# A change to a kernel

A Trainium2 kernel in Tile. Each change is traced through the code before it is run; then its result is given, and at the end why.

## The inputs

From the reference program:

~~~python
D_MODEL = 1024
BATCH = 1
SEQ = 1024
DEPTH = 1
D_MIX = D_MODEL
ATTN_HEADS = 8
ATTN_HEAD_DIM = 64
ATTN_WIDTH = ATTN_HEADS * ATTN_HEAD_DIM
MLSTM_HEADS = 4
MLSTM_HEAD_DIM = 128
MLSTM_WIDTH = MLSTM_HEADS * MLSTM_HEAD_DIM
DILATED_PATTERNS = ((128, 1), (512, 4), (2048, 16))
ATTN_BLOCK = 128
ROPE_THETA = 500000.0
ROPE_DIM = ATTN_HEAD_DIM // 4
CONV_WIDTH = 4
MLSTM_CHUNK = 64
D_FF = 4 * D_MODEL
PLE_DIM = 256
RMS_EPS = 1e-6
IN_PROJ_WIDTH = 3 * ATTN_WIDTH + 4 * MLSTM_WIDTH + 2 * MLSTM_HEADS
kernel_name = "hymba_dilated_attn_mlstm_block"
_first_inputs = setup_inputs
~~~

The reference program's inputs, by name, type and shape:

~~~text
x: float32 [1, 1024, 1024]
p: float32 [1, 1, 1024, 256]
norm_mix_g: float32 [1, 1024]
w_in: float32 [1, 1024, 3592]
conv_w: float32 [1, 4, 1024]
conv_b: float32 [1, 1024]
gate_b: float32 [1, 8]
mlstm_norm_g: float32 [1, 512]
w_out: float32 [1, 1024, 1024]
norm_mlp_g: float32 [1, 1024]
w_up: float32 [1, 1024, 4096]
w_down: float32 [1, 4096, 1024]
norm_ple_g: float32 [1, 1024]
w_ple_gate: float32 [1, 1024, 1024]
w_ple: float32 [1, 256, 1024]
final_norm_g: float32 [1024]
~~~

## The kernel

This version passes the check below.

~~~python
import math
from contextlib import ExitStack
import numpy as np
import concourse.bass as bass
import concourse.tile as tile
from concourse import mybir
from concourse._compat import with_exitstack
F32 = mybir.dt.float32
F32R = mybir.dt.float32r
AF = mybir.ActivationFunctionType
ALU = mybir.AluOpType
PSUM = bass.MemoryType.PSUM
DRAM = bass.MemoryType.DRAM
P = 128
D = 1024
T = 1024
KT = D // P
CH = 512
NCH = T // CH
NB = T // P
AH, AHD = 8, 64
MH, MHD = 4, 128
FF = 4096
PLE = 256
EPS = 1e-6
THETA = 500000.0
PATTERNS = ((128, 1), (512, 4), (2048, 16))
LOW = -1.0e38
C_GMIX, C_GMLP, C_GPLE, C_GFIN = 0, 8, 16, 24
C_CW = 32
C_CB = 64
C_MG = 72
C_GB = 76
NCOL = 80
@with_exitstack
def layer_kernel(ctx, tc, xT, wqk, wv, wgate, wmv, wmqk, wmo, wout, wup, wdown, wpg, wple, pT,
                 cols, cosT, sinT, biasT, identT, maskT, outT):
    nc = tc.nc
    V, S, G, PE = nc.vector, nc.scalar, nc.gpsimd, nc.tensor
    const = ctx.enter_context(tc.tile_pool(name="const", bufs=1))
    act = ctx.enter_context(tc.tile_pool(name="act", bufs=8))
    op = ctx.enter_context(tc.tile_pool(name="op", bufs=16))
    wp = ctx.enter_context(tc.tile_pool(name="wp", bufs=3))
    dram = ctx.enter_context(tc.tile_pool(name="dram", bufs=1, space=DRAM))
    def pair(name, dt=F32R):
        t = act.tile([P, 2, T], dt, name=name, tag="act")
        return t[:, 0], t[:, 1]
    def unit(name, dt=F32R):
        return op.tile([P, T], dt, name=name, tag="op")
    ident = const.tile([P, P], F32, name="ident")
    col = const.tile([P, NCOL], F32, name="col")
    nc.sync.dma_start(col, cols)
    ones = const.tile([P, 1], F32, name="ones")
    V.memset(ones, 1.0)
    mhalf = const.tile([P, NB], F32, name="mhalf")
    V.memset(mhalf, -0.5)
    def load_w(src, name, n=KT * P, eng=V):
        raw = wp.tile([P, KT * P], F32, name=name + "_r", tag="wr", bufs=2)
        nc.sync.dma_start(raw[:, :n], src)
        hi = wp.tile([P, KT * P], F32R, name=name + "_h", tag="wh")
        lo = wp.tile([P, KT * P], F32R, name=name + "_l", tag="wl")
        S.copy(hi[:, :n], raw[:, :n])
        eng.tensor_tensor(lo[:, :n], raw[:, :n], hi.bitcast(F32)[:, :n], op=ALU.subtract)
        return hi, lo
    def split(hl, src, scale=None):
        hi, lo = hl
        if scale is None:
            S.copy(hi, src)
            V.tensor_tensor(lo, src, hi.bitcast(F32), op=ALU.subtract)
        else:
            S.activation(hi, src, AF.Copy, scale=scale)
            V.scalar_tensor_tensor(lo, src, scale, hi.bitcast(F32), op0=ALU.mult, op1=ALU.subtract)
        return hl
    def mm3(ps, wh, wl, xh, xl, start, stop):
        PE.matmul(ps, wh, xh, start=start, stop=False)
        PE.matmul(ps, wh, xl, start=False, stop=False)
        PE.matmul(ps, wl, xh, start=False, stop=stop)
    def proj_chunk(pool, w, acts, evac, name, c, kt_w=P, m=P, off=0):
        wh, wl = w
        n = len(acts)
        ps = pool.tile([P, CH], F32, name=name, tag="mm")
        sl = slice(c * CH, (c + 1) * CH)
        for k in range(n):
            o = off + k * kt_w
            mm3(ps[:m], wh[:, o:o + m], wl[:, o:o + m], acts[k][0][:, sl], acts[k][1][:, sl], k == 0, k == n - 1)
        evac(ps, c, sl)
    def proj(*args, **kw):
        for c in range(NCH):
            proj_chunk(*args, c=c, **kw)
    def col_sum(ps, src, off=0, start=True, stop=True, n=NB):
        for j in range(n):
            PE.matmul(ps[:, off + j:off + j + 1], src[:, j * P:(j + 1) * P], ones, start=start,
                      stop=stop and (start or j == n - 1))
    def bcast_rows(ps, c, n=NB):
        for j in range(n):
            PE.transpose(ps[:, j * P:(j + 1) * P], c[:, j:j + 1].to_broadcast([P, P]), ident)
    def rstd_cols(dst, ssum, tmp):
        V.tensor_scalar(tmp, ssum, 1.0 / D, EPS, op0=ALU.mult, op1=ALU.add)
        G.tensor_tensor(dst, tmp, mhalf, op=ALU.pow)
    mixd = dram.tile([4, P, T], F32, name="mixd")
    qkd = dram.tile([2 * MH, P, T], F32, name="qkd")
    vd = dram.tile([2, P, NB, 256], F32, name="vd")
    sgd = dram.tile([MH, P, T], F32, name="sgd")
    arow = dram.tile([32, T], F32, name="arow")
    mix_scope = ExitStack()
    sm = mix_scope.enter_context(tc.tile_pool(name="sm", bufs=4))
    pmm = mix_scope.enter_context(tc.tile_pool(name="pmm", bufs=3, space=PSUM))
    at_scope = ExitStack()
    mp = at_scope.enter_context(tc.tile_pool(name="mp", bufs=2))
    pss = at_scope.enter_context(tc.tile_pool(name="pss", bufs=1, space=PSUM))
    pst = at_scope.enter_context(tc.tile_pool(name="pst", bufs=2, space=PSUM))
    psa = at_scope.enter_context(tc.tile_pool(name="psa", bufs=1, space=PSUM))
    rstdB = sm.tile([P, T], F32, name="rstdB", bufs=1)
    rcol = sm.tile([P, NB], F32, name="rcol", bufs=1)
    Bcol = sm.tile([P, NB, MH], F32, name="Bcol", bufs=1)
    emm = sm.tile([P, NB, MH], F32, name="emm", bufs=1)
    ghalf = sm.tile([P, MH], F32, name="ghalf", bufs=1)
    def temp(name):
        return mp.tile([P, T], F32, name=name, tag="P", bufs=3)
    def half(name):
        return mp.tile([P, CH + 3], F32, name=name, tag="r2", bufs=4)[:, :CH]
    X = []
    w0 = [load_w(wqk[4 * i], "wqk") for i in range(2)]
    ssum = psa.tile([P, CH], F32, name="ssum", tag="a")
    acc = {}
    for k in range(KT):
        xr = unit("xr", F32)
        nc.sync.dma_start(xr, xT[k])
        X.append(split(pair("x"), xr, col[:, C_GMIX + k:C_GMIX + k + 1]))
        S.activation(xr, xr, AF.Square)
        eng = G if k % 2 else V
        if eng in acc:
            eng.tensor_tensor(acc[eng], acc[eng], xr, op=ALU.add)
        else:
            acc[eng] = xr
    V.tensor_tensor(acc[V], acc[V], acc[G], op=ALU.add)
    col_sum(ssum, acc[V])
    nc.sync.dma_start(ident, identT)
    rtmp = sm.tile([P, NB], F32, name="rtmp", bufs=1)
    rstd_cols(rcol, ssum[:, :NB], rtmp)
    bps = pss.tile([P, T], F32, name="bps", tag="s")
    bcast_rows(bps, rcol)
    S.copy(rstdB, bps)
    S.mul(ghalf, col[:, C_MG:C_MG + MH], 0.5)
    biasS = mp.tile([P, T + P], F32, name="biasS", bufs=1)
    cosS = mp.tile([P, T], F32, name="cosS", bufs=1)
    sinS = mp.tile([P, T], F32, name="sinS", bufs=1)
    nc.sync.dma_start(cosS, cosT)
    nc.sync.dma_start(sinS, sinT)
    nc.sync.dma_start(biasS, biasT)
    V.tensor_tensor(cosS, cosS, rstdB, op=ALU.mult)
    V.tensor_tensor(sinS, sinS, rstdB, op=ALU.mult)
    R = 32
    def gates():
        graw, g1, g2, g3 = [unit("g", F32) for _ in range(4)]
        def ev(ps, c, sl):
            V.tensor_tensor(graw[:2 * R, sl], ps[:2 * R], rstdB[:2 * R, sl], op=ALU.mult)
        proj(pmm, load_w(wgate, "gw", KT * 64, G), X, ev, "g", kt_w=64, m=64)
        gb = col[:, C_GB:C_GB + 1]
        fr, t1, m, A, ir = g1[:R], g2[:R], g2[:R], g3[:R], graw[:R]
        S.activation(fr, graw[R:2 * R], AF.Identity, bias=gb[R:2 * R])
        S.activation(ir, ir, AF.Identity, bias=gb[:R])
        V.scalar_tensor_tensor(t1, fr, -1.0, fr, op0=ALU.mult, op1=ALU.max)
        S.activation(t1, t1, AF.Exp, scale=-1.0)
        S.activation(t1, t1, AF.Ln, bias=1.0)
        V.scalar_tensor_tensor(fr, fr, 0.0, t1, op0=ALU.min, op1=ALU.subtract)
        V.tensor_tensor_scan(m, fr, ir, 0.0, op0=ALU.add, op1=ALU.max)
        V.tensor_tensor(ir, ir, m, op=ALU.subtract)
        V.tensor_tensor(fr[:, 1:], fr[:, 1:], m[:, :T - 1], op=ALU.add)
        V.tensor_tensor(fr, fr, m, op=ALU.subtract)
        mk = temp("mk")[:R]
        nc.sync.dma_start(mk, maskT)
        V.tensor_tensor(fr, fr, mk, op=ALU.mult)
        V.tensor_tensor_scan(A, mk, fr, 0.0, op0=ALU.mult, op1=ALU.add)
        nc.sync.dma_start(arow, A)
        V.tensor_tensor(ir, ir, A, op=ALU.subtract)
        bp = psa.tile([P, CH], F32, name="bp", tag="a")
        for kb in range(NB):
            PE.transpose(bp[:, kb * R:(kb + 1) * R], ir[:, kb * P:(kb + 1) * P], ident[:R, :R])
            PE.transpose(bp[:, 256 + kb * R:256 + (kb + 1) * R], m[:, kb * P:(kb + 1) * P], ident[:R, :R])
        for kb in range(NB):
            S.copy(Bcol[:, kb], bp[:, kb * R + kb:kb * R + R:NB])
        S.activation(emm, bp[:, 256:512].rearrange("p (b h k) -> p b h k", b=NB, h=MH)[:, :, :, 0],
                     AF.Exp, scale=-1.0)
    def values(src, evac, name, eng=G):
        w = [load_w(src[i], name, eng=eng) for i in range(2)]
        for tb in range(NB):
            ps = pmm.tile([P, CH], F32, name=name + "p", tag="mm")
            ts = slice(tb * P, (tb + 1) * P)
            for k in range(KT):
                wh, wl = w[k // 4]
                o = (k % 4) * 256
                mm3(ps[:, :256], X[k][0][:, ts], X[k][1][:, ts], wh[:, o:o + 256], wl[:, o:o + 256],
                    k == 0, k == KT - 1)
            evac(ps, tb)
    def attn_values(hf, eng=G):
        VV = [[unit("vv").rearrange("p (b c) -> p b c", c=256) for _ in range(2)] for _ in range(2)]
        def ev(ps, tb):
            r = rcol[:, tb:tb + 1]
            for i in range(2):
                src = ps[:, i * P:(i + 1) * P].rearrange("p (a c) -> p a c", a=2)
                vv = VV[i][tb // 4][:, tb % 4].rearrange("p (u c) -> p u c", c=64)
                hi, lo = vv[:, 0::3], vv[:, 1:3]
                S.activation(hi, src, AF.Copy, scale=r)
                V.scalar_tensor_tensor(lo, src, r, hi.bitcast(F32), op0=ALU.mult, op1=ALU.subtract)
        values(wv[hf], ev, "av", eng)
        return VV
    def rope(ps, sl):
        q, sh = half("q"), half("sh")
        V.stream_shuffle(sh, ps, [i ^ 8 if i < 16 else i for i in range(32)])
        V.tensor_tensor(q, ps, cosS[:, sl], op=ALU.mult)
        G.tensor_tensor(sh, sh, sinS[:, sl], op=ALU.mult)
        V.tensor_tensor(q, q, sh, op=ALU.add)
        return q
    KSC = -1.0 / math.sqrt(AHD)
    def project_qk(p, w=None):
        QS = [unit("qs") for _ in range(2)]
        KD = [unit("kd") for _ in range(2)]
        KL = unit("kl")
        def ev_q(ps, c, sl):
            q = rope(ps, sl)
            S.copy(QS[0][0:64, sl], q[0:64])
            S.copy(QS[1][64:128, sl], q[64:128])
            V.tensor_tensor(QS[0][64:128, sl], q[0:64], QS[0][0:64, sl].bitcast(F32), op=ALU.subtract)
            V.tensor_tensor(QS[1][0:64, sl], q[64:128], QS[1][64:128, sl].bitcast(F32), op=ALU.subtract)
        def ev_k(ps, c, sl):
            q = rope(ps, sl)
            for a in range(2):
                for b in range(2):
                    S.activation(KD[a][b * 64:(b + 1) * 64, sl], q[a * 64:(a + 1) * 64], AF.Copy, scale=KSC)
            for a in range(2):
                r = slice(a * 64, (a + 1) * 64)
                V.scalar_tensor_tensor(KL[r, sl], q[r], KSC, KD[a][r, sl].bitcast(F32),
                                       op0=ALU.mult, op1=ALU.subtract)
        proj(pmm, w[0] if w else load_w(wqk[p], "wq", eng=G), X, ev_q, "q")
        proj(pmm, w[1] if w else load_w(wqk[4 + p], "wk", eng=G), X, ev_k, "k")
        return QS, KD, KL
    def attention(p, VV, qk):
        QS, KD, KL = qk
        for a in range(2):
            hr = slice(a * 64, (a + 1) * 64)
            lr = slice((1 - a) * 64, (2 - a) * 64)
            for j in range(NB // 2):
                nk = (2 * j + 2) * P
                probs = []
                for i in (2 * j, 2 * j + 1):
                    s = pss.tile([P, T], F32, name="s", tag="s")
                    qs = slice(i * P, (i + 1) * P)
                    for o in range(0, nk, CH):
                        ks = slice(o, min(o + CH, nk))
                        PE.matmul(s[:, ks], QS[a][:, qs], KD[a][:, ks], start=True, stop=False)
                        PE.matmul(s[:, ks], QS[a][hr, qs], KL[hr, ks], start=False, stop=True)
                    pr = temp("pr")
                    mn = sm.tile([P, 1], F32, name="mn")
                    b0 = (NB - 1 - i) * P
                    V.tensor_tensor_reduce(pr[:, :nk], s[:, :nk], biasS[:, b0:b0 + nk], 1.0, -2 * LOW,
                                           op0=ALU.add, op1=ALU.min, accum_out=mn)
                    den = sm.tile([P, 1], F32, name="den")
                    S.activation(pr[:, :nk], pr[:, :nk], AF.Exp, scale=-1.0, bias=mn, accum_out=den)
                    V.reciprocal(den, den)
                    S.activation(pr[:, :nk], pr[:, :nk], AF.Copy, scale=den)
                    probs.append(pr)
                av = psa.tile([P, CH], F32, name="av", tag="a")
                nsb = 2 * j + 2
                for s2 in range(nsb // 2):
                    tp = pst.tile([P, 2, 256], F32, name="tp", tag="t")
                    for u in range(2):
                        sb = slice((2 * s2 + u) * P, (2 * s2 + u + 1) * P)
                        for i in range(2):
                            PE.transpose(tp[:, u, i * P:(i + 1) * P], probs[i][:, sb], ident)
                    ph = mp.tile([P, 2, 256], F32R, name="ph", tag="ph")
                    pl = mp.tile([P, 2, 256], F32R, name="pl", tag="pl")
                    split((ph, pl), tp)
                    for u in range(2):
                        vs = VV[s2 // 2][:, 2 * (s2 % 2) + u, a * P:(a + 1) * P]
                        PE.matmul(av[:, :256], vs, ph[:, u], start=s2 == 0 and u == 0, stop=False)
                        PE.matmul(av[:, :256], vs, pl[:, u], start=False, stop=2 * s2 + u == nsb - 1)
                o = half("o")
                S.copy(o[hr, :256], av[lr, :256])
                V.tensor_tensor(o[hr, :256], o[hr, :256], av[hr, :256], op=ALU.add)
                nc.sync.dma_start(mixd[p, hr, 2 * j * P:(2 * j + 2) * P], o[hr, :256])
    def mvalues(hf, stage):
        st = {}
        def ev(ps, tb):
            if tb % 2 == 0:
                st[0] = stage("v")[:, :CH].rearrange("p (b c) -> p b c", b=2)
            S.activation(st[0][:, tb % 2], ps[:, :256], AF.Copy, scale=rcol[:, tb:tb + 1])
            if tb % 2:
                nc.sync.dma_start(vd[hf, :, tb - 1:tb + 1], st[0])
        values(wmv[hf], ev, "mv")
    def conv_silu(ct, stage):
        w = lambda j: col[:, C_CW + ct * 4 + j:C_CW + ct * 4 + j + 1]
        prev = []
        def ev(ps, c, sl):
            x, y = stage("cx"), stage("cy")[:, :CH]
            V.tensor_tensor(x[:, 3:], ps, rstdB[:, sl], op=ALU.mult)
            if c == 0:
                V.memset(x[:, :3], 0.0)
                prev.append(x)
            else:
                V.tensor_copy(x[:, :3], prev[0][:, CH:])
            V.tensor_scalar(y, x[:, 3:], w(3), col[:, C_CB + ct:C_CB + ct + 1], op0=ALU.mult, op1=ALU.add)
            for j in (2, 1, 0):
                V.scalar_tensor_tensor(y, x[:, j:j + CH], w(j), y, op0=ALU.mult, op1=ALU.add)
            t = stage("ct")[:, :CH]
            S.activation(t, y, AF.Tanh, scale=0.5)
            V.scalar_tensor_tensor(y, t, 1.0, y, op0=ALU.add, op1=ALU.mult)
            nc.sync.dma_start(qkd[ct, :, sl], y)
        proj(pmm, load_w(wmqk[ct], "wm", eng=G), X, ev, "m")
    def out_gate(h, stage):
        def ev(ps, c, sl):
            sg = stage("sg")[:, :CH]
            V.tensor_tensor(sg, ps, rstdB[:, sl], op=ALU.mult)
            S.activation(sg, sg, AF.Tanh, scale=0.5)
            V.tensor_scalar(sg, sg, 1.0, ghalf[:, h:h + 1], op0=ALU.add, op1=ALU.mult)
            nc.sync.dma_start(sgd[h, :, sl], sg)
        proj(pmm, load_w(wmo[h], "wo", eng=G), X, ev, "mo")
    def stage(name):
        return mp.tile([P, CH + 3], F32, name=name, tag="r2", bufs=4)
    qk = project_qk(0, w0)
    gates()
    VV = attn_values(0, V)
    attention(0, VV[0], qk)
    qk = project_qk(1)
    conv_silu(0, stage)
    conv_silu(4, stage)
    attention(1, VV[1], qk)
    qk = project_qk(2)
    VV = attn_values(1)
    conv_silu(1, stage)
    conv_silu(5, stage)
    attention(2, VV[0], qk)
    qk = project_qk(3)
    conv_silu(2, stage)
    conv_silu(6, stage)
    attention(3, VV[1], qk)
    conv_silu(3, stage)
    conv_silu(7, stage)
    at_scope.close()
    psst = mix_scope.enter_context(tc.tile_pool(name="psst", bufs=2, space=PSUM, reuse_waits="tile"))
    psn = mix_scope.enter_context(tc.tile_pool(name="psn", bufs=2, space=PSUM, reuse_waits="tile"))
    psf = mix_scope.enter_context(tc.tile_pool(name="psf", bufs=1, space=PSUM, reuse_waits="tile"))
    cp = mix_scope.enter_context(tc.tile_pool(name="cp", bufs=3, reuse_waits="tile"))
    def half(name, bufs=3):
        return cp.tile([P, CH], F32, name=name, bufs=bufs)
    def stage(name):
        return cp.tile([P, CH], F32, name=name, tag="stage", bufs=2)
    def load_split(src, scale, name, dst):
        r = cp.tile([P, T], F32, name="r", bufs=2)
        nc.sync.dma_start(r, src)
        return split(dst, r, scale)
    def mlstm(h, c, q, k, v, out):
        num = psn.tile([P, CH], F32, name="num", tag="n")
        dsum = half("dsum", 2)
        nkb = (c + 1) * CH // P
        for kb in range(nkb):
            t0 = max(kb * P, c * CH)
            n = (c + 1) * CH - t0
            ts, ks = slice(t0, t0 + n), slice(kb * P, (kb + 1) * P)
            st = psst.tile([P, CH], F32, name="st", tag="st")
            mm3(st[:, :n], k[0][:, ks], k[1][:, ks], q[0][:, ts], q[1][:, ts], True, True)
            w = half("w", 4)
            r = h * NB + kb
            nc.sync.dma_start(w[:, :n], arow[r:r + 1, ts].to_broadcast([P, n]))
            if kb * P >= c * CH:
                G.affine_select(w[:, :P], w[:, :P], pattern=[[1, P]], compare_op=ALU.is_ge,
                                fill=2 * LOW, base=0, channel_multiplier=-1)
            S.activation(w[:, :n], w[:, :n], AF.Exp, bias=Bcol[:, kb, h:h + 1])
            V.tensor_tensor(w[:, :n], w[:, :n], st[:, :n], op=ALU.mult)
            if kb == 0:
                G.tensor_copy(dsum, w)
            else:
                G.tensor_tensor(dsum[:, CH - n:], dsum[:, CH - n:], w[:, :n], op=ALU.add)
            ph = cp.tile([P, CH], F32R, name="mph")
            pl = cp.tile([P, CH], F32R, name="mpl")
            split((ph[:, :n], pl[:, :n]), w[:, :n])
            mm3(num[:, CH - n:], v[0][:, ks], v[1][:, ks], ph[:, :n], pl[:, :n], kb == 0, kb == nkb - 1)
        cl = slice(c * CH, (c + 1) * CH)
        sg = half("sgl")
        nc.sync.dma_start(sg, sgd[h, :, cl])
        sq = stage("sq")
        S.activation(sq, num, AF.Square)
        V.tensor_tensor(sg, sg, num, op=ALU.mult)
        nt = CH // P
        fb = psf.tile([P, CH], F32, name="cs", tag="f")
        col_sum(fb, sq, 0, n=nt)
        col_sum(fb, dsum, nt, n=nt)
        c2 = sm.tile([P, 2 * nt], F32, name="c2", bufs=2)
        V.tensor_copy(c2, fb[:, :2 * nt])
        n2, dn = c2[:, :nt], c2[:, nt:]
        V.scalar_tensor_tensor(dn, dn, -1.0, dn, op0=ALU.mult, op1=ALU.max)
        V.tensor_tensor(dn, dn, emm[:, c * nt:(c + 1) * nt, h], op=ALU.max)
        V.tensor_tensor(dn, dn, dn, op=ALU.mult)
        V.tensor_scalar(n2, n2, 1.0 / MHD, None, op0=ALU.mult)
        V.scalar_tensor_tensor(n2, dn, EPS, n2, op0=ALU.mult, op1=ALU.add)
        V.tensor_scalar(n2, n2, 1e-37, None, op0=ALU.max)
        fcol = sm.tile([P, nt], F32, name="fcol", bufs=2)
        G.tensor_tensor(fcol, n2, mhalf[:, :nt], op=ALU.pow)
        fb = psf.tile([P, CH], F32, name="fb", tag="f")
        bcast_rows(fb, fcol, nt)
        V.tensor_tensor(sg, sg, fb, op=ALU.mult)
        split((out[0][:, cl], out[1][:, cl]), sg)
    def operands(h):
        q = load_split(qkd[h], None, "mq", (unit("mq"), unit("mq")))
        k = load_split(qkd[MH + h], 0.25 / math.sqrt(MHD), "mk", (unit("mk"), unit("mk")))
        vv = (unit("mv"), unit("mv"))
        vr = cp.tile([P, NB, P], F32, name="r", bufs=2)
        nc.sync.dma_start(vr, vd[h // 2, :, :, (h % 2) * P:(h % 2 + 1) * P])
        split(vv, vr.rearrange("p b c -> p (b c)"))
        return q, k, vv
    def add_to(k):
        def ev(ps, c, sl):
            V.tensor_tensor(h[k][:, sl], h[k][:, sl], ps, op=ALU.add)
        return ev
    def out_first(k):
        t = unit("h", F32)
        nc.sync.dma_start(t, xT[k])
        h.append(t)
        proj(pmm, load_w(wout[0, k], "wo", KT // 2 * P), mixa, add_to(k), "o")
    h = []
    mvalues(0, stage)
    out_gate(0, stage)
    out_gate(1, stage)
    mixm = [pair("mixm") for _ in range(MH)]
    mixa = []
    for g in range(2):
        ops = [operands(2 * g + i) for i in range(2)]
        for c in range(NCH):
            for i in range(2):
                mlstm(2 * g + i, c, *ops[i], mixm[2 * g + i])
        if g == 0:
            mvalues(1, stage)
            out_gate(2, stage)
            out_gate(3, stage)
            mixa += [load_split(mixd[p], None, "mixa", pair("mixa")) for p in range(4)]
        for k in range(4):
            out_first(4 * g + k)
    mix_scope.close()
    with ExitStack() as tail:
        tl = tail.enter_context(tc.tile_pool(name="tl", bufs=2, reuse_waits="tile"))
        hid = tail.enter_context(tc.tile_pool(name="hid", bufs=4, reuse_waits="tile"))
        pmm = tail.enter_context(tc.tile_pool(name="pmm2", bufs=6, space=PSUM, reuse_waits="tile"))
        psx = tail.enter_context(tc.tile_pool(name="psx", bufs=1, space=PSUM, reuse_waits="tile"))
        rB = tl.tile([P, T], F32, name="rB", bufs=1)
        def ztile(name):
            return tl.tile([P, T], F32, name=name, tag="z")
        def normed(name, k):
            if k < 4:
                t = hid.tile([P, 2, T], F32R, name=name, tag="hid")
                return t[:, 0], t[:, 1]
            return unit(name), unit(name)
        def ssq(state, src):
            sq = ztile("sq") if state is not None else pair("state", F32)[0]
            S.activation(sq, src, AF.Square)
            if state is None:
                return sq
            V.tensor_tensor(state, state, sq, op=ALU.add)
            return state
        def rstd_rows(state):
            cs = psx.tile([P, T], F32, name="cs2", tag="x")
            col_sum(cs, state)
            a = tl.tile([P, NB], F32, name="ra", tag="ra")
            b = tl.tile([P, NB], F32, name="rb", tag="rb")
            rstd_cols(b, cs[:, :NB], a)
            bp = psx.tile([P, T], F32, name="bp2", tag="x")
            bcast_rows(bp, b)
            S.copy(rB, bp)
        def finish(k, state, gcol):
            state = ssq(state, h[k])
            return state, split(normed("hg", k), h[k], col[:, gcol + k:gcol + k + 1])
        state, hg = None, []
        for k in range(KT):
            proj(pmm, load_w(wout[1, k], "wo", KT // 2 * P), mixm, add_to(k), "o")
            state, o = finish(k, state, C_GMLP)
            hg.append(o)
        rstd_rows(state)
        GR = 4
        NG = FF // P // GR
        state, hp = None, []
        for g in range(NG):
            hidden = []
            for f in range(GR):
                z = ztile("z")
                def ev(ps, c, sl):
                    V.scalar_tensor_tensor(z[:, sl], ps, 0.0, rB[:, sl], op0=ALU.max, op1=ALU.mult)
                proj(pmm, load_w(wup[g * GR + f], "wu"), hg, ev, "u")
                S.activation(z, z, AF.Square)
                hidden.append(split(pair("hidden"), z))
            for k2 in range(KT // 2):
                w = load_w(wdown[g, k2], "wd")
                for i in range(2):
                    k = 2 * k2 + i
                    proj(pmm, w, hidden, add_to(k), "d", off=i * GR * P)
                    if g == NG - 1:
                        state, o = finish(k, state, C_GPLE)
                        hp.append(o)
        rstd_rows(state)
        pp = []
        for k in range(PLE // P):
            pr = ztile("pr2")
            nc.sync.dma_start(pr, pT[k])
            pp.append(split(pair("pp"), pr))
        wpl = []
        for k in range(2):
            pr = ztile("wr2")
            nc.sync.dma_start(pr, wple[k])
            wpl.append(split(pair("wpl"), pr))
        gate = {}
        def ev_gate(k):
            def ev(ps, c, sl):
                ga = ztile("ga")[:, :CH]
                V.tensor_tensor(ga, ps, rB[:, sl], op=ALU.mult)
                S.activation(ga, ga, AF.Tanh, scale=0.5)
                gate[k, c] = ga
            return ev
        def ev_emb(k):
            def ev(ps, c, sl):
                ga = gate[k, c]
                V.scalar_tensor_tensor(ga, ga, 1.0, ps, op0=ALU.add, op1=ALU.mult)
                V.scalar_tensor_tensor(h[k][:, sl], ga, 0.5, h[k][:, sl], op0=ALU.mult, op1=ALU.add)
            return ev
        fin = {}
        def embed(w, k, c):
            sl = slice(c * CH, (c + 1) * CH)
            proj_chunk(pmm, w, hp, ev_gate(k), "pg", c)
            proj_chunk(pmm, wpl[k // 4], pp, ev_emb(k), "pl", c, off=(k % 4) * 2 * P)
            if k == 0:
                if c == 0:
                    fin[0], fin[1] = [t[:, :CH] for t in pair("fin", F32)]
                S.activation(fin[c], h[k][:, sl], AF.Square)
            else:
                sq = ztile("sq3")[:, :CH]
                S.activation(sq, h[k][:, sl], AF.Square)
                V.tensor_tensor(fin[c], fin[c], sq, op=ALU.add)
        def final(c):
            nt = CH // P
            sl = slice(c * CH, (c + 1) * CH)
            cs = psx.tile([P, T], F32, name="cs3", tag="x")
            col_sum(cs, fin[c], n=nt)
            a = tl.tile([P, nt], F32, name="ra3", tag="ra")
            b = tl.tile([P, nt], F32, name="rb3", tag="rb")
            V.tensor_scalar(a, cs[:, :nt], 1.0 / D, EPS, op0=ALU.mult, op1=ALU.add)
            G.tensor_tensor(b, a, mhalf[:, :nt], op=ALU.pow)
            bp = psx.tile([P, T], F32, name="bp3", tag="x")
            bcast_rows(bp, b, nt)
            for k in range(KT):
                if k % 4 == 0:
                    o4 = act.tile([P, 4, CH], F32, name="out", tag="act")
                o = o4[:, k % 4]
                V.scalar_tensor_tensor(o, h[k][:, sl], col[:, C_GFIN + k:C_GFIN + k + 1], bp[:, :CH],
                                       op0=ALU.mult, op1=ALU.mult)
                nc.sync.dma_start(outT[k, :, sl], o)
        LATE = 3
        for k in range(KT - LATE):
            w = load_w(wpg[k], "wpg")
            for c in range(NCH):
                embed(w, k, c)
        ws = [load_w(wpg[k], "wpg") for k in range(KT - LATE, KT)]
        for c in range(NCH):
            for i in range(LATE):
                embed(ws[i], KT - LATE + i, c)
            final(c)
def _tables():
    half = AHD // 4 // 2
    inv = np.power(np.float32(THETA), -np.arange(half, dtype=np.float32) / np.float32(half))
    ang = (np.arange(T, dtype=np.float32)[:, None] * inv[None]).astype(np.float32)
    c, s = np.cos(ang).T, np.sin(ang).T
    cosT = np.ones((P, T), np.float32)
    sinT = np.zeros((P, T), np.float32)
    for a in (0, 64):
        cosT[a:a + half], cosT[a + half:a + 2 * half] = c, c
        sinT[a:a + half], sinT[a + half:a + 2 * half] = -s, s
    dist = np.arange(P)[:, None] + (NB - 1) * P - np.arange(T + P)[None]
    mult = np.zeros(dist.shape)
    for w, d in PATTERNS:
        mult += (dist >= 0) & (dist % d == 0) & (dist // d <= w // d)
    bias = np.full(dist.shape, LOW, np.float32)
    bias[mult > 0] = np.log(mult[mult > 0])
    bias = -bias
    mask = (np.arange(T)[None] >= (np.arange(32) % NB)[:, None] * P).astype(np.float32)
    return cosT, sinT, bias.astype(np.float32), np.eye(P, dtype=np.float32), mask
def kernel(**inputs):
    import concourse.bacc as _bacc
    from concourse.bass_utils import run_bass_kernel_spmd as _run
    a = {n: np.asarray(v) for n, v in inputs.items()}
    def tiles(w):
        k, n = w.shape
        return w.reshape(k // P, P, n // P, P).transpose(2, 1, 0, 3).reshape(n // P, P, k)
    def vtiles(w):
        return w.reshape(2, 4, P, 2, 256).transpose(3, 0, 2, 1, 4).reshape(2, 2, P, T)
    def vec(v):
        return v.reshape(-1, P).T
    w_in = a["w_in"][0]
    cols = np.zeros((P, NCOL), np.float32)
    cols[:, C_GMIX:C_GMIX + 8] = vec(a["norm_mix_g"][0])
    cols[:, C_GMLP:C_GMLP + 8] = vec(a["norm_mlp_g"][0])
    cols[:, C_GPLE:C_GPLE + 8] = vec(a["norm_ple_g"][0])
    cols[:, C_GFIN:C_GFIN + 8] = vec(a["final_norm_g"])
    for j in range(4):
        cols[:, C_CW + j:C_CW + 32:4] = vec(a["conv_w"][0, j])
    cols[:, C_CB:C_CB + 8] = vec(a["conv_b"][0])
    cols[:, C_MG:C_MG + 4] = vec(a["mlstm_norm_g"][0])
    cols[:64, C_GB] = np.repeat(a["gate_b"][0], 8)
    wg = np.repeat(w_in[:, 3584:], 8, axis=1).reshape(KT, P, 64).transpose(1, 0, 2).reshape(P, KT * 64)
    wd = a["w_down"][0].reshape(8, 4, P, 4, 2, P).transpose(0, 3, 2, 4, 1, 5).reshape(8, 4, P, 1024)
    wpl = a["w_ple"][0].reshape(2, P, 2, 4, P).transpose(2, 1, 3, 0, 4).reshape(2, P, 1024)
    cosT, sinT, bias, ident, mask = _tables()
    arrays = {
        "xT": a["x"][0].T.reshape(KT, P, T), "wqk": tiles(w_in[:, :1024]), "wv": vtiles(w_in[:, 1024:1536]),
        "wgate": wg, "wmv": vtiles(w_in[:, 2560:3072]), "wmqk": tiles(w_in[:, 1536:2560]),
        "wmo": tiles(w_in[:, 3072:3584]), "wout": np.stack([tiles(a["w_out"][0][i * 512:(i + 1) * 512]) for i in range(2)]), "wup": tiles(a["w_up"][0]),
        "wdown": wd, "wpg": tiles(a["w_ple_gate"][0]), "wple": wpl,
        "pT": a["p"][0, 0].T.reshape(2, P, T), "cols": cols, "cosT": cosT, "sinT": sinT, "biasT": bias,
        "identT": ident, "maskT": mask,
    }
    arrays = {n: np.ascontiguousarray(v) for n, v in arrays.items()}
    nc = _bacc.Bacc("TRN2", target_bir_lowering=False, num_devices=1)
    args = [nc.dram_tensor(n, v.shape, mybir.dt.from_np(v.dtype), kind="ExternalInput").ap()
            for n, v in arrays.items()]
    args.append(nc.dram_tensor("outT", (KT, P, T), F32, kind="ExternalOutput").ap())
    with tile.TileContext(nc) as tc:
        layer_kernel(tc, *args)
    r = _run(nc, [arrays], core_ids=[0])
    out = np.asarray(r.results[0]["outT"]).reshape(D, T)
    return np.ascontiguousarray(out.T).reshape(1, T, D)
~~~

## The check

Each version is built for the chip and then run in the instruction-level simulator with its race detector on. The run must end, and the outputs must be finite and agree with the reference within bounds. A version can fail by a data race, a semaphore race, a deadlock, NaN or inf, wrong values, a read of memory that it has not written, or a refusal by the build. The simulator fills memory that was never written with NaN and refuses most reads of bytes that still belong to an earlier tile. Tile gives a tile its slot at its first write; tiles of one tag take their slots in the order in which the code first writes them, while other ready work may be reordered; a deadlock over slots is found when the kernel is built. The race detector takes semaphore waits and drains, with what follows from them, as order. Queue order serves between TensorE's matmuls and transposes, except in the row-tile case below; on another engine it does not order a compute instruction's write after an earlier compute instruction's read, whatever the distance. It also counts as data races, when nothing orders them, two engines on one PSUM bank and 32-partition quadrant, reads included; two matmuls from different row tiles of one tiling mode into one bank and quadrant; and two Pool instructions in which different Q7 cores both read or both write the same 16 partitions, the cores being counted from each operand's start partition. A wait on an engine's compute instruction covers its earlier compute instructions. Most reads of SBUF or PSUM bytes last written under another tensor's name are refused, padding included.

## Change 1, to the kernel above

~~~diff
--- before.py
+++ after.py
@@ -39,7 +39,7 @@
     V, S, G, PE = nc.vector, nc.scalar, nc.gpsimd, nc.tensor
     const = ctx.enter_context(tc.tile_pool(name="const", bufs=1))
     act = ctx.enter_context(tc.tile_pool(name="act", bufs=8))
-    op = ctx.enter_context(tc.tile_pool(name="op", bufs=16))
+    op = ctx.enter_context(tc.tile_pool(name="op", bufs=14))
     wp = ctx.enter_context(tc.tile_pool(name="wp", bufs=3))
     dram = ctx.enter_context(tc.tile_pool(name="dram", bufs=1, space=DRAM))
     def pair(name, dt=F32R):
@@ -117,8 +117,6 @@
     ghalf = sm.tile([P, MH], F32, name="ghalf", bufs=1)
     def temp(name):
         return mp.tile([P, T], F32, name=name, tag="P", bufs=3)
-    def half(name):
-        return mp.tile([P, CH + 3], F32, name=name, tag="r2", bufs=4)[:, :CH]
     X = []
     w0 = [load_w(wqk[4 * i], "wqk") for i in range(2)]
     ssum = psa.tile([P, CH], F32, name="ssum", tag="a")
@@ -206,7 +204,8 @@
         values(wv[hf], ev, "av", eng)
         return VV
     def rope(ps, sl):
-        q, sh = half("q"), half("sh")
+        q = mp.tile([P, CH], F32, name="q")
+        sh = mp.tile([P, CH], F32, name="sh")
         V.stream_shuffle(sh, ps, [i ^ 8 if i < 16 else i for i in range(32)])
         V.tensor_tensor(q, ps, cosS[:, sl], op=ALU.mult)
         G.tensor_tensor(sh, sh, sinS[:, sl], op=ALU.mult)
@@ -275,7 +274,7 @@
                         vs = VV[s2 // 2][:, 2 * (s2 % 2) + u, a * P:(a + 1) * P]
                         PE.matmul(av[:, :256], vs, ph[:, u], start=s2 == 0 and u == 0, stop=False)
                         PE.matmul(av[:, :256], vs, pl[:, u], start=False, stop=2 * s2 + u == nsb - 1)
-                o = half("o")
+                o = mp.tile([P, 256], F32, name="o")
                 S.copy(o[hr, :256], av[lr, :256])
                 V.tensor_tensor(o[hr, :256], o[hr, :256], av[hr, :256], op=ALU.add)
                 nc.sync.dma_start(mixd[p, hr, 2 * j * P:(2 * j + 2) * P], o[hr, :256])
@@ -302,7 +301,7 @@
             V.tensor_scalar(y, x[:, 3:], w(3), col[:, C_CB + ct:C_CB + ct + 1], op0=ALU.mult, op1=ALU.add)
             for j in (2, 1, 0):
                 V.scalar_tensor_tensor(y, x[:, j:j + CH], w(j), y, op0=ALU.mult, op1=ALU.add)
-            t = stage("ct")[:, :CH]
+            t = x[:, :CH]
             S.activation(t, y, AF.Tanh, scale=0.5)
             V.scalar_tensor_tensor(y, t, 1.0, y, op0=ALU.add, op1=ALU.mult)
             nc.sync.dma_start(qkd[ct, :, sl], y)
@@ -316,7 +315,7 @@
             nc.sync.dma_start(sgd[h, :, sl], sg)
         proj(pmm, load_w(wmo[h], "wo", eng=G), X, ev, "mo")
     def stage(name):
-        return mp.tile([P, CH + 3], F32, name=name, tag="r2", bufs=4)
+        return mp.tile([P, CH + 3], F32, name=name, tag="stage", bufs=3)
     qk = project_qk(0, w0)
     gates()
     VV = attn_values(0, V)
@@ -445,6 +444,8 @@
         def ztile(name):
             return tl.tile([P, T], F32, name=name, tag="z")
         def normed(name, k):
+            if k == KT - 1:
+                return pair(name)
             if k < 4:
                 t = hid.tile([P, 2, T], F32R, name=name, tag="hid")
                 return t[:, 0], t[:, 1]
~~~

### Trace

1. The diff, in order.
 - `op` goes from `bufs=16` to `bufs=14`, each slot `[P, T]` at 4 bytes (4096 B per partition). Its tag "op" serves `unit()` everywhere.
 - The outer `half` (tag "r2") is removed.
 - `rope` takes `q` and `sh` from `mp` under their own names, `[P, CH]`, bufs 2 from the pool.
 - `attention` takes `o` as `[P, 256]`, bufs 2.
 - `conv_silu` makes `t` a view `x[:, :CH]` instead of a stage tile.
 - The outer `stage` has tag "stage", `bufs=3`.
 - `normed` returns `pair(name)` (tag "act", 8 slots) for k = 7, instead of two units.

2. Space while `mp` is open. Old "r2": 4 × 515 × 4 = 8240 B. New: q 2 × 2048 + sh 2 × 2048 + o 2 × 1024 + stage 3 × 2060 = 4096 + 4096 + 2048 + 6180 = 16420 B, which is 8180 B more. `op` gives back 2 × 4096 = 8192 B. The net is 12 B less; with rows padded to 32 B (2060 to 2080) the growth is 8160 B against 8192 B. The later phases only shrink. Space closes.

3. Does `t = x[:, :CH]` destroy the carried columns? For c = 0, `prev.append(x)` keeps x, and c = 1 reads `prev[0][:, CH:]`, columns 512 to 514. The Tanh writes columns 0 to 511. The taps `x[:, j:j + CH]` for j = 2, 1, 0 feed y, and Tanh reads the final y, so every tap read precedes the overwrite through the dependency on y. The ranges are disjoint from the carry. Values hold.

4. Do three stage slots suffice in `conv_silu`? First writes run x0, y0, x1, y1. x0 takes slot 0, y0 slot 1, x1 slot 2. `V.tensor_copy(x[:, :3], prev[0][:, CH:])` is x0's last read and stands before y1's first write, so y1 may take slot 0, or slot 1 after y0's DMA. `mvalues` and `out_gate` use the later `cp` stage, which is unchanged. No cycle here.

5. Are `q`, `sh`, `o` well formed? `stream_shuffle` writes all of sh, then V writes all of q from `ps` and `cosS`; G multiplies sh, which is in SBUF, by `sinS`. q's readers come right after in `ev_q` or `ev_k`. For `o`, S writes `o[hr, :256]`, V adds, and the DMA reads only `hr`. Each byte read has a writer under that name. One live tile of each at a time fits 2 slots.

6. Op slots in the attention phase. `project_qk` holds 2 + 2 + 1 = 5, `gates` 4, `attn_values` 4. With qk(0) and the gates live that is 9; with VV beside them 13. Attention itself needs 5 + 4 = 9. The eight `xr` tiles come earlier, and all are freed by the sums. 14 is enough.

7. Op slots in the tail. h holds 8. hg for k = 0 to 3 lies in `hid`; k = 4, 5, 6 take 6 units; k = 7 is now a pair. 8 + 6 = 14, an exact fit. hp for 4 to 6 takes the hg units after the last `wup` projection. The figure 14 seems to be counted from this phase.

8. Act slots in the tail. During `wout[1]`: mixm 4, state 1, hg[7] 1, so 6 of 8. In the FFN: hg[7] 1 plus hidden 4, with 3 to spare. In group 7: hidden 4, state, hp[7], with hg[7] dying after its up projections. Later: hp[7] 1, pp 2, wpl 2, fin 1 = 6, which leaves at least 2 for `out`. That closes.

9. Op slots in the mLSTM phase. `operands(h)` takes units mq ×2, mk ×2, mv ×2 = 6. For g = 0, `ops` holds 12, within 14. Then `out_first(0..3)` writes four `unit("h", F32)` tiles; the first two fit in slots 13 and 14, the others wait for head 0 or head 1 operands, whose mLSTM work stands before them. The pending `mixm` writes need X to leave `act`, but the X readers `mvalues(1, stage)`, `out_gate(2, stage)`, `out_gate(3, stage)` take no op slot. So g = 0 can finish.

10. For g = 1: who frees the four h tiles? `add_to(k)` writes them, and the tail reads and updates them up to `final`, so 4 slots stay held. Tiles of the tag are first written in code order, so they precede `operands(2)`. Then head 2 takes 6 (total 10), and head 3 takes mq hi, lo and mk hi, lo (total 14). The `split(vv, ...)` of head 3 needs slots 15 and 16.

11. Can a head 2 tile be freed first? The loop is `for c in range(NCH): for i in range(2)`, giving mlstm(2,0), mlstm(3,0), mlstm(2,1), mlstm(3,1). At c = 1 head 2 reads q columns 512 to 1023 and k and v blocks 0 to 7, so all six tiles live until mlstm(2,1) reads them. Head 3's mq and mk live until mlstm(3,1). Nothing is freed by mlstm(2,0).

12. Could mlstm(2,1) be scheduled ahead of mlstm(3,0)? The latter has kb = 0 to 3, each with an `mph` and `mpl` of bufs 3. Their readers are `mm3(num[...], v[0][:, ks], v[1][:, ks], ph, pl, ...)`, which need head 3's v. kb = 0, 1, 2 fill the three slots and kb = 3 waits. mlstm(2,1)'s first `mph` write comes after kb = 3's in tag order, so it waits as well. The circle is: head 3's v waits for a head 2 op slot; that slot waits for mlstm(2,1); that waits for `mph`; `mph` waits for matmuls on head 3's v. With 16 slots, 4 + 12 fitted exactly.

13. Weighing. The conv alias, new tags, space and the tail all close. The op tag needs 16 live slots at g = 1 and has 14, and the order of first writes leaves no schedule around it. The forecast is a deadlock over slots, found when the kernel is built, before any run.

Verdict before the run: it deadlocks (chance of passing: 4 in 100).

### Result

The version deadlocked.

~~~text
DeadlockException: Deadlock detected!
Tile mv_5501 (needed by I-5505, InstTensorCopy from kernel.py::68) is waiting for a slot of tag 'op' of pool 'op' (bufs=14); all of that tag's slots are held by h_5327, h_5363, h_5399, h_5435, mk_5477, mk_5478, mk_5495, mk_5496, mq_5471, mq_5472, mq_5489, mq_5490, mv_5483, mv_5484.
Tile mph_5688 (needed by I-5690, InstTensorCopy from kernel.py::68) is waiting for a slot of tag 'mph' (without tag= or offset=, a tile's tag is its name) of pool 'cp' (bufs=3); all of that tag's slots are held by mph_5631, mph_5650, mph_5669.
Tile w_5781 (needed by I-5782, InstDMACopy from kernel.py::363) is waiting for a slot of tag 'w' (without tag= or offset=, a tile's tag is its name) of pool 'cp' (bufs=4); all of that tag's slots are held by w_5680, w_5733, w_5749, w_5765.
Tile wo_h_6240 (needed by I-6242, InstTensorCopy from kernel.py::62) is waiting for a slot of tag 'wh' of pool 'wp' (bufs=3); all of that tag's slots are held by wo_h_6115, wo_h_6151, wo_h_6187.
Tile wo_r_6317 (needed by I-6318, InstDMACopy from kernel.py::59) is waiting for a slot of tag 'wr' of pool 'wp' (bufs=2); all of that tag's slots are held by wo_r_6238, wo_r_6277.
Tile st_5812 (needed by I-5813, InstMatmult from kernel.py::75) is waiting for a slot of tag 'st' (without tag= or offset=, a tile's tag is its name) of pool 'psst' (bufs=2); all of that tag's slots are held by st_5777, st_5793.
Tile o_6133 (needed by I-6134, InstMatmult from kernel.py::75) is waiting for a slot of tag 'mm' of pool 'pmm' (bufs=3); all of that tag's slots are held by o_6083, o_6097, o_6119.
If the tiles on a line above must be live at the same time, raise bufs= for their tag or give some of them another tag.
  line 622, in kernel: with tile.TileContext(nc) as tc:
~~~

## Trying a fix

Steps 9 to 12 found this fault: h_5327 to h_5435 plus six tiles of head 2 and mq_5489, mq_5490, mk_5495, mk_5496 fill the 14 slots, so mv_5501 waits, and behind it mph_5688. A repair must hold at most two h tiles while both heads' operands live.

~~~diff
--- before.py
+++ after.py
@@ -433,6 +433,6 @@
             out_gate(3, stage)
             mixa += [load_split(mixd[p], None, "mixa", pair("mixa")) for p in range(4)]
-        for k in range(4):
-            out_first(4 * g + k)
+        for k in range(2) if g == 0 else range(2, KT):
+            out_first(k)
     mix_scope.close()
     with ExitStack() as tail:
~~~

Group 0 now ends with two h tiles, and 2 + 12 = 14 fits in group 1. The other six h tiles follow its operands, and the mLSTM work that frees those slots needs neither `wp` nor `pmm`. `act` still holds mixm 4 + mixa 4, no bytes are added, and h keeps its index order. The risk is a fault behind the deadlock: the 32 B left in the attention phase, or the tail's exact 8 + 6. Both totals close, so a pass is likely. Chance of passing: 88 in 100.

The patched version passed the check.

The pass confirms that 2 + 12 `op` tiles fit and that space and the tail close; the patched version was not run on a chip. The patch cures the fault for the check, keeps the whole change, and gives up only the place of `out_first(2)` and `out_first(3)` before group 1. "A repair must hold at most two h tiles" is too strict: head 3's v pair could use another tag with room. The 32 B that the try calls "left" are what the change saves against the layout before it (step 2), not the free space of the attention phase.

## Why change 1 failed

The deciding rule comes from the check's text: tiles of one tag are first written in the code's order, and a tile that finds every slot of its tag held waits until one is released. A long-lived tile written between two groups of short-lived ones therefore counts against the second group. Before the change `bufs=16` protected these lines, since 4 + 12 fitted exactly.

On a chip. The build stops while the instructions are being ordered, so no program exists and nothing reaches a chip.

The trace in hindsight. Steps 10 to 12 decided it, and they hold: the count of live tiles, the wait at head 3's v, and the wait for a fourth `mph` all stand in the message as forecast. The tail count of step 7, 8 + 6 = 14, fits the chosen figure.

The patched version keeps `bufs=14` and every line of the change and passes, so the doubts over space (step 2), the `t = x[:, :CH]` alias (step 3), the `stage`, `q`, `sh` and `o` slots (steps 4 and 5), the attention count (step 6) and the tail fit (steps 7 and 8) are settled for the check. The run showed no second fault behind the deadlock.

To carry over. When `bufs` of a tag shared by several phases is lowered, count the live tiles at every phase, including long-lived ones written between two groups of short-lived ones. Where the count exceeds the slots, follow whether a holder can be released before the waiting tile's readers must run.
